# A change to a kernel

A Trainium2 kernel in raw Bass for eight cores. Each change is traced through the code before it is run; then its result is given, and at the end why.

## The reference

~~~python
import jax, jax.numpy as jnp
from jax import lax
import numpy as np
D_MODEL = 2048
BATCH = 1
SEQ = 8192
DEPTH = 1
EPS = 1e-6
MEM_LEN = 256
CHUNK = 128
A_GROUP_DIM = 128
A_GROUPS = D_MODEL // A_GROUP_DIM
A_WIDTH = A_GROUPS * A_GROUP_DIM
QK_NOPE = 128
QK_ROPE = 64
V_DIM = 128
MLA_HEADS = D_MODEL // V_DIM
Q_LORA = 512
KV_LORA = 512
MLA_WIDTH = MLA_HEADS * V_DIM
QK_DIM = QK_NOPE + QK_ROPE
ROPE_THETA = 10000.0
Q_BLOCK = 128
MEM_HEADS = 4
MEM_HEAD_DIM = D_MODEL // MEM_HEADS
MEM_WIDTH = MEM_HEADS * MEM_HEAD_DIM
N_BRANCH = 3
BRANCH_WIDTH = D_MODEL
IN_SIZES = (A_WIDTH, A_WIDTH, A_WIDTH,
            Q_LORA, KV_LORA, QK_ROPE, MLA_WIDTH,
            MEM_WIDTH, MEM_WIDTH)
IN_TOTAL = int(sum(IN_SIZES))
IN_SPLITS = [int(o) for o in np.cumsum(IN_SIZES)[:-1]]
kernel_name = "hybrid_gmlp_mla_memory_gated"
def rmsnorm(x, g):
    xf = x.astype(jnp.float32)
    xf = xf * lax.rsqrt(jnp.mean(xf * xf, axis=-1, keepdims=True) + EPS)
    return xf.astype(x.dtype) * g
def layernorm(x, g, b):
    xf = x.astype(jnp.float32)
    mu = jnp.mean(xf, axis=-1, keepdims=True)
    var = jnp.mean(jnp.square(xf - mu), axis=-1, keepdims=True)
    return ((xf - mu) * lax.rsqrt(var + EPS)).astype(x.dtype) * g + b
def rope_tables(positions):
    inv_freq = 1.0 / (ROPE_THETA ** (jnp.arange(0, QK_ROPE, 2, dtype=jnp.float32) / QK_ROPE))
    ang = positions.astype(jnp.float32)[..., None] * inv_freq
    return jnp.cos(ang), jnp.sin(ang)
def apply_rope(t, cos, sin):
    t1, t2 = jnp.split(t, 2, axis=-1)
    cos = cos.astype(t.dtype)
    sin = sin.astype(t.dtype)
    return jnp.concatenate([t1 * cos - t2 * sin, t2 * cos + t1 * sin], axis=-1)
def chunked_spatial_gating(u_raw, v_raw, ln_g, ln_b, w_s, b_s):
    B, S, _ = u_raw.shape
    u = jax.nn.gelu(u_raw)
    v = layernorm(jax.nn.gelu(v_raw), ln_g, ln_b)
    vc = v.reshape(B, S // CHUNK, CHUNK, A_GROUPS, A_GROUP_DIM)
    causal = jnp.tril(jnp.ones((CHUNK, CHUNK), dtype=w_s.dtype))
    ws = w_s * causal[None]
    sv = jnp.einsum('gts,bcsgd->bctgd', ws, vc) + b_s.T[None, None, :, :, None]
    return u * sv.reshape(B, S, A_WIDTH)
def latent_attention(c_q, c_kv, k_rope, cos, sin, q_norm_g, w_uq, kv_norm_g, w_ukv):
    B, S, _ = c_q.shape
    q = (rmsnorm(c_q, q_norm_g) @ w_uq).reshape(B, S, MLA_HEADS, QK_DIM)
    q_nope, q_pe = jnp.split(q, [QK_NOPE], axis=-1)
    q_pe = apply_rope(q_pe, cos[:, :, None, :], sin[:, :, None, :])
    q = jnp.concatenate([q_nope, q_pe], axis=-1)
    kv = (rmsnorm(c_kv, kv_norm_g) @ w_ukv).reshape(B, S, MLA_HEADS, QK_NOPE + V_DIM)
    k_nope, v = jnp.split(kv, [QK_NOPE], axis=-1)
    k_pe = apply_rope(k_rope, cos, sin)
    k_pe = jnp.broadcast_to(k_pe[:, :, None, :], (B, S, MLA_HEADS, QK_ROPE))
    k = jnp.concatenate([k_nope, k_pe], axis=-1)
    qh = q.transpose(0, 2, 1, 3)
    kh = k.transpose(0, 2, 1, 3)
    vh = v.transpose(0, 2, 1, 3)
    n_blk = S // Q_BLOCK
    q_blocks = qh.reshape(B, MLA_HEADS, n_blk, Q_BLOCK, QK_DIM).transpose(2, 0, 1, 3, 4)
    scale = QK_DIM ** -0.5
    key_pos = jnp.arange(S)
    def one_block(args):
        qi, bi = args
        s = jnp.einsum('bhqd,bhkd->bhqk', qi, kh).astype(jnp.float32) * scale
        q_pos = bi * Q_BLOCK + jnp.arange(Q_BLOCK)
        mask = key_pos[None, :] <= q_pos[:, None]
        s = jnp.where(mask[None, None], s, -1e30)
        p = jax.nn.softmax(s, axis=-1).astype(vh.dtype)
        return jnp.einsum('bhqk,bhkd->bhqd', p, vh)
    o = lax.map(one_block, (q_blocks, jnp.arange(n_blk)))
    return o.transpose(1, 0, 3, 2, 4).reshape(B, S, MLA_WIDTH)
def memory_attention(q_m, mem, mem_norm_g, w_mem_kv):
    B, S, _ = q_m.shape
    kv = rmsnorm(mem, mem_norm_g) @ w_mem_kv
    k_m, v_m = jnp.split(kv.reshape(B, MEM_LEN, 2, MEM_HEADS, MEM_HEAD_DIM), 2, axis=2)
    k_m, v_m = k_m[:, :, 0], v_m[:, :, 0]
    q = q_m.reshape(B, S, MEM_HEADS, MEM_HEAD_DIM)
    s = jnp.einsum('bshd,bmhd->bhsm', q, k_m).astype(jnp.float32) * (MEM_HEAD_DIM ** -0.5)
    p = jax.nn.softmax(s, axis=-1).astype(v_m.dtype)
    return jnp.einsum('bhsm,bmhd->bshd', p, v_m).reshape(B, S, MEM_WIDTH)
def hybrid_layer(x, mem, cos, sin, g_pre, w_in, a_ln_g, a_ln_b, a_w_s, a_b_s,
                 q_norm_g, w_uq, kv_norm_g, w_ukv, mem_norm_g, w_mem_kv,
                 w_gate, b_gate, w_branch, w_out, g_post):
    B, S, D = x.shape
    h = rmsnorm(x, g_pre)
    proj = h @ w_in
    u, v, z_a, c_q, c_kv, k_rope, z_b, q_m, z_m = jnp.split(proj, IN_SPLITS, axis=-1)
    y_a = chunked_spatial_gating(u, v, a_ln_g, a_ln_b, a_w_s, a_b_s) * jax.nn.silu(z_a)
    y_b = latent_attention(c_q, c_kv, k_rope, cos, sin, q_norm_g, w_uq, kv_norm_g, w_ukv) * jax.nn.silu(z_b)
    y_m = memory_attention(q_m, mem, mem_norm_g, w_mem_kv) * jax.nn.silu(z_m)
    y = jnp.stack([y_a, y_b, y_m], axis=2)
    p = jnp.einsum('bsnc,ncd->bsnd', y, w_branch)
    gates = jax.nn.sigmoid(h @ w_gate + b_gate).reshape(B, S, N_BRANCH, D)
    merged = jnp.sum(gates * p, axis=2)
    out = merged @ w_out
    return x + rmsnorm(out, g_post)
def setup_inputs(seed: int = 0) -> dict:
    key = jax.random.key(seed)
    ks = jax.random.split(key, 24)
    f32 = jnp.float32
    L, D = DEPTH, D_MODEL
    def w(k, shape, fan_in):
        return jax.random.normal(k, shape, f32) * (fan_in ** -0.5)
    def gain(k, shape):
        return 1.0 + 0.02 * jax.random.normal(k, shape, f32)
    def bias(k, shape):
        return 0.01 * jax.random.normal(k, shape, f32)
    return {
        "x": jax.random.normal(ks[0], (BATCH, SEQ, D), f32),
        "mem": jax.random.normal(ks[1], (BATCH, MEM_LEN, D), f32),
        "positions": jnp.broadcast_to(jnp.arange(SEQ, dtype=jnp.int32)[None], (BATCH, SEQ)),
        "g_pre": gain(ks[2], (L, D)),
        "w_in": w(ks[3], (L, D, IN_TOTAL), D),
        "a_ln_g": gain(ks[4], (L, A_WIDTH)),
        "a_ln_b": bias(ks[5], (L, A_WIDTH)),
        "a_w_s": w(ks[6], (L, A_GROUPS, CHUNK, CHUNK), CHUNK),
        "a_b_s": gain(ks[7], (L, A_GROUPS, CHUNK)),
        "q_norm_g": gain(ks[8], (L, Q_LORA)),
        "w_uq": w(ks[9], (L, Q_LORA, MLA_HEADS * QK_DIM), Q_LORA),
        "kv_norm_g": gain(ks[10], (L, KV_LORA)),
        "w_ukv": w(ks[11], (L, KV_LORA, MLA_HEADS * (QK_NOPE + V_DIM)), KV_LORA),
        "mem_norm_g": gain(ks[12], (L, D)),
        "w_mem_kv": w(ks[13], (L, D, 2 * MEM_WIDTH), D),
        "w_gate": w(ks[14], (L, D, N_BRANCH * D), D),
        "b_gate": bias(ks[15], (L, N_BRANCH * D)),
        "w_branch": w(ks[16], (L, N_BRANCH, BRANCH_WIDTH, D), BRANCH_WIDTH),
        "w_out": w(ks[17], (L, D, D), D),
        "g_post": gain(ks[18], (L, D)),
    }
def reference(x, mem, positions, g_pre, w_in, a_ln_g, a_ln_b, a_w_s, a_b_s,
              q_norm_g, w_uq, kv_norm_g, w_ukv, mem_norm_g, w_mem_kv,
              w_gate, b_gate, w_branch, w_out, g_post):
    cos, sin = rope_tables(positions)
    for l in range(DEPTH):
        x = hybrid_layer(x, mem, cos, sin, g_pre[l], w_in[l], a_ln_g[l], a_ln_b[l],
                         a_w_s[l], a_b_s[l], q_norm_g[l], w_uq[l], kv_norm_g[l], w_ukv[l],
                         mem_norm_g[l], w_mem_kv[l], w_gate[l], b_gate[l], w_branch[l],
                         w_out[l], g_post[l])
    return x
~~~

## The kernel

This version passes the check below. Parts that the changes do not touch are left out, as marked.

~~~python
import numpy as np
import concourse.bass as bass
import concourse.mybir as mybir
from concourse.bass_utils import run_bass_kernel_spmd
F32 = mybir.dt.float32
BF16 = mybir.dt.bfloat16
I32 = mybir.dt.int32
AF = mybir.ActivationFunctionType
ALU = mybir.AluOpType
AX = mybir.AxisListType
P = 128
S = 8192
D = 2048
NCORE = 8
TOK = 1024
EPS = 1e-6
PIECE = 2048
PAGE = 512
TWO_PI = float(2.0 * np.pi)
C1 = 6.28125
C2 = float(2.0 * np.pi - 6.28125)
PC = {}
# ... lines 23 to 26 left out
    PC[_name] = _n
    _n += _cnt
NPIECE = _n
SM_GPRE, SM_QNG, SM_KVG, SM_MEMG, SM_BGATE, SM_CST = 0, 16, 20, 24, 40, 88
SM_IF = 96
SM_N = 128
ROW_LNG, ROW_LNB, ROW_BS, ROW_GPOST = 0, 2048, 4096, 6144
def _fm_pieces(W):
    K, C = W.shape
    kc = K // P
    n = C // P
    t = W.reshape(kc, P, n, P).transpose(2, 1, 0, 3)
    if kc == 16:
        return np.ascontiguousarray(t).reshape(n, P, PIECE)
    raise ValueError
def _tm_pieces(W):
    K, C = W.shape
    g = C // 512
    t = W.reshape(4, 4, P, g, 512).transpose(3, 0, 2, 1, 4)
    return np.ascontiguousarray(t).reshape(g * 4, P, PIECE)
# ... lines 47 to 53 left out
    wu, wv, wza, wcq, wckv, wkr, wzb, wqm, wzm = [w_in[:, o[i]:o[i + 1]] for i in range(9)]
# ... lines 55 to 57 left out
    wcQ = np.ascontiguousarray(wcq.reshape(16, P, 512).transpose(1, 0, 2))
# ... lines 59 to 120 left out
class Sched:
    ENGS = ("pe", "act", "dve", "pool", "sp")
    def __init__(self):
        self.ops = []
        self.where = {}
    def place(self, name, *spans):
        pages = []
        for lo, n in spans:
            pages += [("pg", i) for i in range(lo // PAGE, (lo + n - 1) // PAGE + 1)]
        assert self.where.setdefault(name, tuple(pages)) == tuple(pages)
    def pages(self, names):
        out = {}
        for r in names:
            for q in self.where.get(r, (r,)):
                out[q] = None
        return tuple(out)
    def add(self, eng, fn, reads=(), writes=()):
        op = _Op()
        op.eng, op.fn, op.reads, op.writes = eng, fn, self.pages(reads), self.pages(writes)
        op.dma, op.key, op.ndma = False, None, 0
        op.idx = len(self.ops)
        self.ops.append(op)
        return op
    def dma(self, eng, fn, key, n, reads=(), writes=()):
        op = self.add(eng, fn, reads, writes)
        op.dma, op.key, op.ndma = True, key, n
        return op
# ... lines 148 to 219 left out
        def _(h):
            run("pe", h)
        @block.scalar
        def _(h):
            run("act", h)
        @block.vector
        def _(h):
            run("dve", h)
        @block.gpsimd
        def _(h):
            run("pool", h)
        @block.sync
        def _(h):
            run("sp", h)
def build():
# ... lines 235 to 254 left out
    sb = lambda name, shape, dtype: es.enter_context(nc.sbuf_tensor(name, shape, dtype))
    AR = sb("AR", [P, 205 * 512], BF16)
# ... lines 257 to 261 left out
    ps = es.enter_context(nc.psum_tensor("ps", [P, 8, 512], F32))
    sc = Sched()
    def v2(kb, n, dtype=BF16):
        o = int(kb * 512)
        a = AR[:, o:o + n * (1 if dtype == BF16 else 2)]
        return a if dtype == BF16 else a.bitcast(dtype)
    def v3(kb, a, b, dtype=BF16):
        return v2(kb, a * b, dtype).rearrange("p (a b) -> p a b", a=a)
    def place(name, kb, nkb):
        sc.place(name, (int(kb * 1024), int(nkb * 1024)))
    def pair(b):
        return ps[:, b:b + 2, :].rearrange("p b c -> p (b c)")
    def pregs(b, n=2):
        return tuple("ps%d" % (b + i) for i in range(n))
    def mm32(out_pair_b, w3, act3, h, ks):
        ins = None
        for k in ks:
            for half in range(2):
                ins = h.matmul(ps[:, out_pair_b + half, :], w3[:, k, :], act3(k)[:, half * 512:(half + 1) * 512],
                               start=(k == 0), stop=(k == 15))
        return ins
# ... lines 283 to 286 left out
    def load_piece(idx, dst_ap, region, key):
        def fn(h, sem, idx=idx, dst_ap=dst_ap):
            h.dma_start(out=dst_ap, in_=wts[idx]).then_inc(sem, 16)
        sc.dma("pool", fn, key, 1, writes=(region,))
    class WStream:
        def __init__(self, name, kbs, plist):
            self.name, self.plist = name, plist
            self.bufs = [v2(k, PIECE) for k in kbs]
            for i, k in enumerate(kbs):
                place((name, i), k, 4)
            self.issued = 0
            self.used = 0
        def _issue_upto(self, n):
            while self.issued < min(n, len(self.plist)):
                i = self.issued
                b = i % len(self.bufs)
                load_piece(self.plist[i], self.bufs[b], (self.name, b), "%s%d" % (self.name, b))
                self.issued += 1
        def next(self, held=0):
            i = self.used
            self._issue_upto(i + len(self.bufs) - held)
            self.used += 1
            b = i % len(self.bufs)
            return self.bufs[b], (self.name, b)
        def prefetch(self, n=None):
            self._issue_upto(self.used + (len(self.bufs) if n is None else n))
    cnt_ = {"eb": 0, "sb": 0, "pt": 0, "ob": 0, "mb": 0, "pp": 0, "sg": 0}
    def rot(name, n):
        v = cnt_[name] % n
        cnt_[name] += 1
        return v
# ... lines 318 to 323 left out
    wcq = v3(98, 16, 512)
# ... lines 325 to 344 left out
    CQN = ("cqn",)
# ... lines 346 to 356 left out
    def load_xa(u, parts):
        n, b = ORDER[u], u % 2
        per = 16 // parts
        for q in range(parts):
            def fn(h, sem, q=q):
                h.dma_start(out=v2(114 + 16 * b + 16 // parts * q, 512 * per), in_=xaT[n][:, q * per * 512:(q + 1) * per * 512]).then_inc(sem, 16)
            sc.dma("pool", fn, "xa%d_%d" % (b, q), 1, writes=(("xa", b, q),) if parts == 4 else tuple(("xa", b, r) for r in range(4)))
    ORDER = [1, 3, 0, 2, 5, 4, 7, 6, 9, 8, 11, 10, 13, 12, 15, 14]
    for q in range(4):
        def ld(h, sem, q=q):
            h.dma_start(out=wca[:, 4 * q:4 * q + 4, :], in_=wcA_d[:, 4 * q:4 * q + 4, :]).then_inc(sem, 16)
        sc.dma("pool", ld, "wcA%d" % q, 1, writes=(("wcA", q),))
        def ldx(h, sem, q=q):
            h.dma_start(out=v2(114 + 4 * q, 2048), in_=xaT[ORDER[0]][:, q * 2048:(q + 1) * 2048]).then_inc(sem, 16)
        sc.dma("pool", ldx, "xa0_%d" % q, 1, writes=(("xa", 0, q),))
    sc.dma("pool", lambda h, sem: h.dma_start(out=ident[:], in_=ident_d[:, :]).then_inc(sem, 16), "ident", 1, writes=("ident",))
    load_xa(1, 4)
    sc.dma("pool", lambda h, sem: h.dma_start(out=wcq[:, :, :], in_=wcQ_d[:, :, :]).then_inc(sem, 16), "wcQ", 1, writes=("wcQ",))
    def scale_w(ks, w_, reg):
        for k in ks:
            sc.add("dve", lambda h, k=k: h.tensor_scalar(out=w_[:, k, :], in0=w_[:, k, :], scalar1=small[:, SM_GPRE + k:SM_GPRE + k + 1],
                                                       scalar2=None, op0=ALU.mult), reads=(reg, "small"), writes=(reg,))
# ... lines 379 to 385 left out
        add = lambda *x, **y: ops.append(lambda: sc.add(*x, **y))
# ... lines 387 to 406 left out
    KPE = tuple(("kpe2", n) for n in range(16))
    v16 = lambda ap: ap.rearrange("p (n c) -> p n c", n=16)
    def ang_all(add, a, ra):
        for half in range(2):
            add("dve", lambda h, half=half: h.tensor_copy(out=stat[:, 192:224], in_=posi[:, half * 32:half * 32 + 32]), reads=("posi",), writes=("posf",))
            add("dve", lambda h, half=half: h.tensor_tensor(out=a[:, half * 1024:(half + 1) * 1024].rearrange("p (b f) -> p b f", f=32),
                                               in0=stat[:, 192:224].unsqueeze(2).broadcast_to([P, 32, 32]),
                                               in1=small[:, SM_IF:SM_IF + 32].unsqueeze(1).broadcast_to([P, 32, 32]), op=ALU.mult),
                reads=("posf", "small"), writes=(ra,))
# ... lines 416 to 422 left out
    def ang_own(add, a, ra):
        add("sp_dma", None)
        add("dve", lambda h: h.tensor_scalar(out=a, in0=scr[3][:, 0:1024].bitcast(I32), scalar1=invf, scalar2=None, op0=ALU.mult), reads=(("scr", 3), "small"), writes=(ra,))
# ... lines 426 to 431 left out
    XA = lambda b: tuple(("xa", b, q) for q in range(4))
    scale_cq = [True]
    NQ, NQ_ = 2, 2
# ... lines 435 to 450 left out
            def mm(h):
                ins = None
                for k in range(4 * q, 4 * q + 4):
                    xs = xt[:, k, b * 128:(b + 1) * 128]
                    if is_q:
                        ins = h.matmul(ps[:, bank, :], xs, wcq[:, k, :], start=(k == 0), stop=(k == 15))
                    else:
                        h.matmul(ps[:, bank, :], xs, wca[:, k, 0:512], start=(k == 0), stop=(k == 15))
                        ins = h.matmul(ps[:, kr, b * 64:(b + 1) * 64], xs, wca[:, k, 512:576],
                                       start=(k == 0 and (u >= NQ or b == 0)), stop=(k == 15), skip_group_check=(u < NQ))
                return ins
            sc.add("pe", mm, reads=(("xa", xb_, q), "wcQ" if is_q else ("wcA", q)), writes=pregs(bank, 1) + (() if is_q else pregs(kr, 1)))
        def lat_out(slot, bank):
            sc.add("dve", lambda h: h.tensor_copy(out=craw[:, slot, :], in_=ps[:, bank, :]), reads=pregs(bank, 1), writes=(("craw", slot),))
            sc.add("act", lambda h: h.activation(out=ckvn[:, 0, n * 512:(n + 1) * 512], in_=craw[:, slot, :], func=AF.Square, accum_out=ssq[:, slot:slot + 1]),
                   reads=(("craw", slot),), writes=(jk, sr))
# ... lines 467 to 492 left out
            def mm_bc(h):
                ins = None
                for k in range(16):
                    ins = h.matmul(ps[:, kr, 384:512], ones[:], sq[:, k, 0:128], start=(k == 0), stop=(k == 15))
                return ins
            sc.add("pe", mm_bc, reads=tuple(("sq", q) for q in range(4)) + ("ones",), writes=pregs(kr, 1))
        def mm_ms(h):
            ins = None
            for b in range(4):
                for k in range(16):
                    ins = h.matmul(ps[:, kr, 256 + b:257 + b], sq[:, k, b * 128:(b + 1) * 128], ones[:, 0:1], start=(k == 0), stop=(k == 15))
            return ins
# ... lines 505 to 529 left out
    def tile_tail(u):
# ... lines 531 to 537 left out
            def tr(h, i=i):
                ins = None
                for kk_ in range(2):
                    for b in range(4):
                        ins = h.transpose(tb[i][:, kk_ * 512 + b * 128:kk_ * 512 + (b + 1) * 128], cn[:, b, (2 * i + kk_) * 128:(2 * i + kk_ + 1) * 128], ident[:])
                return ins
            sc.add("pe", tr, reads=tuple(("cn", b) for b in range(4)) + ("ident",), writes=pregs(6 + i, 1))
        def trk(h):
            ins = None
            for b in range(4):
                ins = h.transpose(kt_[:, b * 128:(b + 1) * 128], kro[:, b, :, :].rearrange("p d c -> p (d c)"), ident[:])
            return ins
        sc.add("pe", trk, reads=("kro", "ident"), writes=pregs(kr, 1))
        for kk_ in range(2):
            sc.add("act", lambda h, kk_=kk_: h.activation(out=ckvn[:, kk_, tsl], in_=tb[0][:, kk_ * 512:(kk_ + 1) * 512], func=AF.Copy,
                                                         scale=small[:, SM_KVG + kk_:SM_KVG + kk_ + 1]), reads=pregs(6, 1) + ("small",), writes=(("ckvn", n),))
            sc.add("dve", lambda h, kk_=kk_: h.tensor_scalar(out=ckvn[:, 2 + kk_, tsl], in0=tb[1][:, kk_ * 512:(kk_ + 1) * 512],
                                                            scalar1=small[:, SM_KVG + 2 + kk_:SM_KVG + 3 + kk_], scalar2=None, op0=ALU.mult),
                   reads=pregs(7, 1) + ("small",), writes=(("ckvn", n),))
        sc.add("act", lambda h: h.activation(out=kpe2[:, tsl], in_=kt_[:, 0:512], func=AF.Copy), reads=pregs(kr, 1), writes=(("kpe2", n),))
        if own:
            j = n // 2
            bank = rot("mb", 4)
            qb = ps[:, bank, :].bitcast(BF16)
            def trq(h):
                ins = None
                for k in range(4):
                    ins = h.transpose(qb[:, k * 128:(k + 1) * 128], cn[:, 4, k * 128:(k + 1) * 128], ident[:])
                return ins
# ... lines 567 to 574 left out
        place(("kT", t), 80 + t, 1)
        sc.place(("vaug", t), (96 * 1024 + t * 4 * 258, 4 * 258))
    VAUG = tuple(("vaug", t) for t in range(16))
    yb = v3(113, 16, 1024)
    for h_ in range(16):
        place(("yb", h_), 113 + 2 * h_, 2)
    qn = [v2(145 + 2 * i, 1024) for i in range(2)]
    qr = [v2(149 + 2 * i, 1024) for i in range(2)]
    for i in range(2):
        for hf in range(2):
            place(("qn", i, 512 * hf), 145 + 2 * i + hf, 1)
            place(("qr", i, 512 * hf), 149 + 2 * i + hf, 1)
    pT = [v3(153 + 2 * i, 2, 512) for i in range(4)]
    for i in range(4):
        place(("pT", i), 153 + 2 * i, 2)
    maskb = v3(161, 8, 128)
    place("maskb", 161, 2)
    on = [v3(163 + i, 3, 128) for i in range(2)]
    for i in range(2):
        place(("on", i), 163 + i, 1)
    rcp = [stat[:, 96 + 4 * i:100 + 4 * i] for i in range(2)]
    QSC = float(192.0 ** -0.5)
    NHEAD = 16
    PASSES = ((0, 2), (3, 5), (6, 7))
    wsh = WStream("wh", (189, 193), [PC["head"] + h for h in range(16)])
    def head_weights():
        w, wr = wsh.next()
        return w.rearrange("p (k c) -> p k c", k=4), wr
    def steps_of(hd):
        out = []
        for pi, (ja, jb) in enumerate(PASSES):
            for G in range(jb + 1):
                jl = max(ja, G)
                n = (jb + 1 - jl) * 128
                m = 512 // n
                for p0 in range(0, 4, m):
                    out.append(dict(hd=hd, pi=pi, ja=ja, jb=jb, jl=jl, n=n, G=G, i=len(out),
                                    kes=[G * 8 + 2 * (p0 + q) for q in range(m)], last=False))
            out[-1]["last"] = True
        return out
    def rot(name, n):
        v = cnt_[name] % n
        cnt_[name] += 1
        return v
    def head_weights():
        w, wr = wsh.next()
        return w.rearrange("p (k c) -> p k c", k=4), wr
    def q_units(hd, wh, wr):
        units = []
        for half in range(2):
            hs = slice(half * 512, (half + 1) * 512)
            for kind in range(2):
                st = {}
                def part(ks, kind=kind, hs=hs, st=st):
                    if ks[0] == 0:
                        st["b"] = 4 + rot("eb", 2)
                    b = st["b"]
                    def fn(h, b=b):
                        ins = None
                        for k in ks:
                            ins = h.matmul(ps[:, b, :], wh[:, k, kind * 128:kind * 128 + 128], cqn[:, k, hs], start=(k == 0), stop=(k == 3))
                        return ins
                    sc.add("pe", fn, reads=(wr,) + CQN, writes=pregs(b, 1))
                    if ks[-1] != 3:
                        return
                    if kind == 0:
                        sc.add("dve", lambda h: h.tensor_scalar(out=qn[hd % 2][:, hs], in0=ps[:, b, :], scalar1=QSC, scalar2=None, op0=ALU.mult),
                               reads=pregs(b, 1), writes=(("qn", hd % 2, hs.start),))
                    else:
                        emit_qr(hd, hs, b)
                units.append(lambda part=part: part((0, 1)))
                units.append(lambda part=part: part((2, 3)))
        return units
    def emit_qr(hd, hs, b):
        sc.add("dve", lambda h: h.scalar_tensor_tensor(out=qr[hd % 2][:, hs], in0=ps[:, b, :], scalar=QSC, in1=Tq[:, hs], op0=ALU.mult, op1=ALU.mult),
               reads=pregs(b, 1) + ("Tq0", "Tq1"), writes=(("qr", hd % 2, hs.start),))
    def k_units(t, wh, wr):
        st = {}
        def part(ks):
            if ks[0] == 0:
                st["b"] = 4 + rot("eb", 2)
            b = st["b"]
            def fn(h):
                ins = None
                for k in ks:
                    ins = h.matmul(ps[:, b, :], wh[:, k, 256:384], ckvn[:, k, t * 512:(t + 1) * 512], start=(k == 0), stop=(k == 3))
                return ins
            sc.add("pe", fn, reads=(wr, ("ckvn", t)), writes=pregs(b, 1))
            if ks[-1] == 3:
                sc.add("dve", lambda h: h.tensor_copy(out=kT[:, t * 512:(t + 1) * 512], in_=ps[:, b, :]), reads=pregs(b, 1), writes=(("kT", t),))
        return [lambda: part((0, 1)), lambda: part((2, 3))]
    def v_units(t, wh, wr):
        st = {}
        def part(bis):
# ... lines 669 to 671 left out
            def fn(h):
                ins = None
                for bi in bis:
                    blk = t * 4 + bi
                    for k in range(4):
                        ins = h.matmul(ps[:, b, bi * 128:(bi + 1) * 128], ckvn[:, k, blk * 128:(blk + 1) * 128], wh[:, k, 384:512],
                                       start=(k == 0), stop=(k == 3))
                return ins
# ... lines 680 to 683 left out
        return [lambda: part((0, 1)), lambda: part((2, 3))]
    def tile_units(t, wh, wr):
        return k_units(t, wh, wr) + v_units(t, wh, wr)
    def emit_qk(s):
        sb = 2 * rot("sb", 2)
        s["sb"] = sb
        hd, n, G = s["hd"], s["n"], s["G"]
        c0, c1 = s["jl"] * 128, (s["jb"] + 1) * 128
        masked = G >= s["ja"]
        q_, r_ = qn[hd % 2], qr[hd % 2]
        def fn(h):
            for i, ke in enumerate(s["kes"]):
                for r in range(2):
                    kb = ke + r
                    h.matmul(ps[:, sb + r, i * n:(i + 1) * n], kT[:, kb * 128:(kb + 1) * 128], q_[:, c0:c1],
                             start=(i == 0), stop=False, skip_group_check=True)
            ins = None
            for i, ke in enumerate(s["kes"]):
                for r in range(2):
                    kb = ke + r
                    ins = h.matmul(ps[:, sb + r, i * n:(i + 1) * n], kpe2[:, kb * 128:(kb + 1) * 128],
                                   r_[:, c0:c1], start=False, stop=True, skip_group_check=True)
            return ins
        sc.add("pe", fn, reads=tuple(sorted({("kT", ke // 4) for ke in s["kes"]})) + tuple(sorted({("kpe2", ke // 4) for ke in s["kes"]}))
               + tuple(("qn", hd % 2, o) for o in (0, 512)) + tuple(("qr", hd % 2, o) for o in (0, 512)),
               writes=pregs(sb))
    def emit_exp(s):
        w = s["n"] * len(s["kes"])
        pt = rot("pt", 4)
        s["pt"] = pt
        sb = s["sb"]
        sc.add("act", lambda h: h.activation(out=pT[pt][:, :, 0:w], in_=ps[:, sb:sb + 2, 0:w], func=AF.Exp), reads=pregs(sb), writes=(("pT", pt),))
    def emit_min(s):
        if s["G"] < s["ja"]:
            return
        k0, m, n, pt = s["kes"][0] % 8, len(s["kes"]), s["n"], s["pt"]
        for r in range(2):
            ev = pT[pt][:, r, 0:m * n].rearrange("p (i c) -> p i c", c=n)[:, :, 0:128]
            mv = maskb.rearrange("p (i r) c -> p r i c", r=2)[:, r, k0 // 2:k0 // 2 + m, :]
            sc.add("dve", lambda h, ev=ev, mv=mv: h.tensor_tensor(out=ev, in0=ev, in1=mv, op=ALU.min), reads=(("pT", pt), "maskb"), writes=(("pT", pt),))
    def emit_pv(s):
        if s["i"] in first_of_pass:
            cnt_["cur"] = 6 + rot("ob", 2)
        ob = cnt_["cur"]
        pt, n = s["pt"], s["n"]
        def fn(h):
            ins = None
            for i, ke in enumerate(s["kes"]):
                for r in range(2):
                    kb = ke + r
                    for j in range(s["jl"], s["jb"] + 1):
                        o = (j - s["ja"]) * 129
                        ins = h.matmul(ps[:, ob, o:o + 129], pT[pt][:, r, i * n + (j - s["jl"]) * 128:i * n + (j - s["jl"] + 1) * 128],
                                       vaug[:, kb, :], start=(kb == 0 and j == s["ja"]), stop=(kb == 8 * j + 7), skip_group_check=True)
            return ins
        sc.add("pe", fn, reads=(("pT", pt),) + tuple(sorted({("vaug", ke // 4) for ke in s["kes"]})), writes=pregs(ob, 1))
        return ob
    def emit_final(s, ob):
        hd, ja, nj = s["hd"], s["ja"], s["jb"] + 1 - s["ja"]
        f = ob - 6
        ov = ps[:, ob, 0:nj * 129].rearrange("p (j c) -> p j c", c=129)
        sc.add("dve", lambda h: h.reciprocal(out=rcp[f][:, 0:nj], in_=ov[:, :, 128]), reads=pregs(ob, 1), writes=(("rcp", f),))
        for j in range(nj):
            sc.add("dve", lambda h, j=j: h.tensor_scalar(out=on[f][:, j, :], in0=ov[:, j, 0:128], scalar1=rcp[f][:, j:j + 1], scalar2=None, op0=ALU.mult),
                   reads=pregs(ob, 1) + (("rcp", f),), writes=(("on", f),))
        def tr():
            b = 4 + rot("eb", 2)
            tb = ps[:, b, :].bitcast(BF16)
            def fn(h):
                ins = None
                for j in range(nj):
                    ins = h.transpose(tb[:, j * 128:(j + 1) * 128], on[f][:, j, :], ident[:])
                return ins
            sc.add("pe", fn, reads=(("on", f), "ident"), writes=pregs(b, 1))
            sc.add("dve", lambda h: h.tensor_copy(out=yb[:, hd, ja * 128:(ja + nj) * 128], in_=tb[:, 0:nj * 128]), reads=pregs(b, 1), writes=(("yb", hd),))
        return tr
    for u in range(16):
        if u == 0:
            tile_main(0)
            scale_w(range(16), wcq, "wcQ")
            sc.dma("pool", lambda h, sem: h.dma_start(out=tri[:], in_=tri_d[:, :]).then_inc(sem, 16), "tri", 1, writes=("tri",))
        else:
            tile_main(u)
        if u + 2 < 16:
            load_xa(u + 2, 1)
        if u == 2:
            wsh.prefetch()
        if 1 <= u < 6:
            for op in qops[3 * (u - 1):3 * u]:
                op()
    sc.dma("pool", lambda h, sem: h.dma_start(out=v2(161, 1024), in_=mask_d[:, :]).then_inc(sem, 16), "mask", 1, writes=("maskb",))
    sc.add("dve", lambda h: h.memset(vaug[:, :, 128:129], 1.0), writes=VAUG)
    all_steps = []
    for hd in range(NHEAD):
        all_steps += steps_of(hd)
    per_head = len(all_steps) // NHEAD
    n_c = len([s for s in all_steps[:per_head] if s["pi"] == 2])
    n_ab = per_head - n_c
    first_of_pass = {s["i"] for q, s in enumerate(all_steps[:per_head]) if q == 0 or all_steps[q - 1]["last"]}
    wh0, wr0 = head_weights()
    for t in range(6):
        for u in tile_units(t, wh0, wr0):
            u()
        if t == 1:
            tile_tail(15)
            sc.add("act", lambda h: h.activation(out=rstd_o, in_=rstd_o, func=AF.Sqrt, bias=EPS, scale=1.0 / D), reads=("rstd_o",), writes=("rstd_o",))
    for u in q_units(0, wh0, wr0):
        u()
    rest = []
    for t in range(6, 16):
        rest += tile_units(t, wh0, wr0)
    fill, done, span_ = rest, 0, n_ab
    HT_KB = [165 + 2 * k for k in range(8)] + [2 * k for k in range(8)]
    hT = lambda k: v2(HT_KB[k], 1024)
    for k in range(16):
        place(("hT", k), HT_KB[k], 2)
    HT = tuple(("hT", k) for k in range(16))
    STG_KB = [32 + 4 * i for i in range(8)] + [137, 141]
    stg = [v2(kb, 1024, F32) for kb in STG_KB]
    for i in range(10):
        place(("stg", i), STG_KB[i], 4)
    def load_stg(k):
        i = 8 + k % 2 if k < 8 else k - 8
        sc.dma("sp", lambda h, sem: h.dma_start(out=stg[i], in_=xoT_d[:, k * 1024:(k + 1) * 1024]).then_inc(sem, 16), "stg%d" % i, 1, writes=(("stg", i),))
    def scale_stg(k):
        i = 8 + k % 2 if k < 8 else k - 8
        sc.add("dve", lambda h: h.scalar_tensor_tensor(out=hT(k), in0=stg[i], scalar=small[:, SM_GPRE + k:SM_GPRE + k + 1],
                                                     in1=rstd_o, op0=ALU.mult, op1=ALU.mult), reads=(("stg", i), "rstd_o", "small"), writes=(("hT", k),))
    MSC = float(512.0 ** -0.5)
    pl_z = []
    for c in range(16):
        pl_z.append(PC["zb"] + c)
        if c >= 4 and c < 12:
            pl_z += [PC["memk"] + 2 * (c - 4), PC["memk"] + 2 * (c - 4) + 1]
    pl_z += [q for c in range(16) for q in (PC["zm"] + c, PC["memv"] + c)]
    RING = (181, 185, 16, 20, 24, 28)
    wsz = WStream("wz", RING, pl_z)
    memn = v3(189, 16, 256)
    place("memn", 189, 8)
    msq = v3(64, 16, 256)
    place("msq", 64, 8)
    kmT = v3(72, 16, 256)
    place("kmT", 72, 8)
    vm = v3(80, 2, 2048)
    place("vm", 80, 8)
    Ah = [v3(88 + 8 * i, 16, 256) for i in range(2)]
    for i in range(2):
        for q in range(8):
            place(("Ah", i, q), 88 + 8 * i + q, 1)
    pm = v3(104, 2, 1024)
    for i in range(2):
        place(("pm", i), 104 + 2 * i, 2)
    rs = v2(108, 1024, F32)
    place("rs", 108, 4)
    zt = [v2(145 + 2 * i, 1024) for i in range(2)]
    tmpb = [v2(149 + 2 * i, 1024) for i in range(2)]
    for i in range(2):
        place(("zt", i), 145 + 2 * i, 2)
        place(("tmpb", i), 149 + 2 * i, 2)
    ym = v3(32, 16, 1024)
    for k in range(16):
        place(("ym", k), 32 + 2 * k, 2)
    pend = {}
    emit_qk(all_steps[0])
    emit_exp(all_steps[0])
    for g, s in enumerate(all_steps):
        i, hd = s["i"], s["hd"]
        if i == n_ab and hd + 1 < NHEAD:
            whn, wrn = head_weights()
            fill = q_units(hd + 1, whn, wrn)
            for t in range(6):
                fill += tile_units(t, whn, wrn)
            done, span_, base = 0, n_c, n_ab
        elif i == 0:
            if hd > 0:
                fill = []
                for t in range(6, 16):
                    fill += tile_units(t, whn, wrn)
            done, span_, base = 0, n_ab - 1, 0
        if hd == NHEAD - 1:
            if i == 0:
                wsz.prefetch(2)
            if i == n_ab:
                for k in range(8, 16):
                    load_stg(k)
                wsz.prefetch()
                sc.dma("pool", lambda h, sem: h.dma_start(out=v2(189, 4096), in_=memT[:, :]).then_inc(sem, 16), "memn", 1, writes=("memn",))
            if i >= n_ab + 5 and i - n_ab - 5 < 8:
                scale_stg(8 + i - n_ab - 5)
        if hd == 0 and i >= 4 and i < 12:
            sl = slice((i - 4) * 128, (i - 3) * 128)
            sc.add("dve", lambda h, sl=sl: h.reciprocal(out=rstd_o[:, sl], in_=rstd_o[:, sl]), reads=("rstd_o",), writes=("rstd_o",))
        if 1 <= hd < 9:
            if i == 0:
                load_stg(hd - 1)
            if i == n_ab:
                scale_stg(hd - 1)
        if g + 1 < len(all_steps):
            emit_qk(all_steps[g + 1])
            emit_exp(all_steps[g + 1])
        emit_min(s)
        goal = min(len(fill), -(-len(fill) * (i - base + 1) // span_))
        while done < goal:
            fill[done]()
            done += 1
        if i == per_head - 1:
            fill, done = [], 0
        if g in pend:
            pend.pop(g)()
        for s in ([all_steps[g - 1]] if g else []) + ([s] if g + 1 == len(all_steps) else []):
            ob = emit_pv(s)
            if s["last"]:
                pend[g + 2] = emit_final(s, ob)
    for g in sorted(pend):
        pend[g]()
    def next_pair():
        return 2 * rot("pp", 3)
    def single():
        return 6 + rot("sg", 2)
    def proj(ws, act3, act_regs, parts=(range(16),)):
        w, wr = ws.next()
        w3 = w.rearrange("p (k c) -> p k c", k=16)
        b = next_pair()
        for ks in parts:
            sc.add("pe", lambda h, ks=ks: mm32(b, w3, act3, h, ks), reads=(wr,) + tuple(act_regs[ks.start:ks.stop]), writes=pregs(b))
        return b
    def mem_k(c):
        w, wr = wsz.next()
        w3 = w.rearrange("p (k c) -> p k c", k=16)
        bank = single()
        def mm(h):
            ins = None
            for k in range(16):
                ins = h.matmul(ps[:, bank, 0:256], w3[:, k, :], memn[:, k, :], start=(k == 0), stop=(k == 15))
            return ins
        sc.add("pe", mm, reads=(wr, "memn"), writes=pregs(bank, 1))
        sc.add("act", lambda h: h.activation(out=kmT[:, c, :], in_=ps[:, bank, 0:256], func=AF.Copy), reads=pregs(bank, 1), writes=("kmT",))
    sc.add("dve", lambda h: h.tensor_tensor(out=msq, in0=memn, in1=memn, op=ALU.mult), reads=("memn",), writes=("msq",))
    for c in range(16):
        b = proj(wsz, hT, HT, (range(8), range(8, 12), range(12, 16)) if c == 0 else (range(16),))
        z = zt[c % 2]
        sc.add("act", lambda h, b=b, z=z: h.activation(out=z, in_=pair(b), func=AF.Silu), reads=pregs(b), writes=(("zt", c % 2),))
        sc.add("dve", lambda h, c=c, z=z: h.tensor_tensor(out=yb[:, c, :], in0=yb[:, c, :], in1=z, op=ALU.mult),
               reads=(("yb", c), ("zt", c % 2)), writes=(("yb", c),))
        if c == 0:
            bank = single()
            def mm_ssm(h, bank=bank):
                ins = None
                for k in range(16):
                    ins = h.matmul(ps[:, bank, 0:256], ones[:], msq[:, k, :], start=(k == 0), stop=(k == 15))
                return ins
            sc.add("pe", mm_ssm, reads=("msq", "ones"), writes=pregs(bank, 1))
            mtmp = v2(88, 256, F32)
            mrst = v2(89, 256, F32)
            sc.add("act", lambda h, bank=bank: h.activation(out=mtmp, in_=ps[:, bank, 0:256], func=AF.Sqrt, bias=EPS, scale=1.0 / D),
                   reads=pregs(bank, 1), writes=(("Ah", 0, 0),))
            sc.add("dve", lambda h: h.reciprocal(out=mrst, in_=mtmp), reads=(("Ah", 0, 0),), writes=(("Ah", 0, 1),))
            for k in range(16):
                sc.add("dve", lambda h, k=k: h.scalar_tensor_tensor(out=memn[:, k, :], in0=memn[:, k, :], scalar=small[:, SM_MEMG + k:SM_MEMG + k + 1],
                                                                  in1=mrst, op0=ALU.mult, op1=ALU.mult),
                       reads=("memn", ("Ah", 0, 1), "small"), writes=("memn",))
        if c >= 4 and c < 12:
            mem_k(2 * (c - 4))
            mem_k(2 * (c - 4) + 1)
    QRING = (153, 157, 161, 189, 193, 197)
    vbank = 6
    for c in range(16):
        b = proj(wsz, hT, HT)
        sc.add("act", lambda h, b=b, c=c: h.activation(out=ym[:, c, :], in_=pair(b), func=AF.Silu), reads=pregs(b), writes=(("ym", c),))
        grp, kq = c // 4, c % 4
        w, wr = wsz.next()
        w3 = w.rearrange("p (k c) -> p k c", k=4)
        def mm_vm(h, w3=w3, kq=kq):
            ins = None
            for mb in range(2):
                for kk in range(4):
                    ins = h.matmul(ps[:, 6 + mb, :], memn[:, kq * 4 + kk, mb * 128:(mb + 1) * 128], w3[:, kk, :],
                                   start=(kq == 0 and kk == 0), stop=(kq == 3 and kk == 3))
            return ins
        sc.add("pe", mm_vm, reads=(wr, "memn"), writes=pregs(6, 2))
        if kq == 3:
            for mb in range(2):
                sc.add("dve", lambda h, mb=mb, grp=grp: h.tensor_copy(out=vm[:, mb, grp * 512:(grp + 1) * 512], in_=ps[:, 6 + mb, :]),
                       reads=pregs(6 + mb, 1), writes=("vm",))
    wsq = WStream("wq", (153, 157, 161) + RING[0:6], [PC["qm"] + i for i in range(16)])
    wsq.prefetch()
    def absorb_units(hm):
        pcs = [wsq.next(q) for q in range(4)]
        units = []
        for q in range(8):
            def unit(q=q):
                bank = single()
                def mm(h):
                    ins = None
                    for i2 in range(2):
                        fi = 2 * q + i2
                        for dc in range(4):
                            ins = h.matmul(ps[:, bank, i2 * 256:(i2 + 1) * 256], pcs[dc][0][:, fi * 128:(fi + 1) * 128], kmT[:, hm * 4 + dc, :],
                                           start=(dc == 0), stop=(dc == 3))
                    return ins
                sc.add("pe", mm, reads=tuple(p_[1] for p_ in pcs) + ("kmT",), writes=pregs(bank, 1))
                dst = Ah[hm % 2][:, 2 * q:2 * q + 2, :].rearrange("p a b -> p (a b)")
                if q % 2:
                    sc.add("act", lambda h: h.activation(out=dst, in_=ps[:, bank, :], func=AF.Copy, scale=MSC), reads=pregs(bank, 1), writes=(("Ah", hm % 2, q),))
                else:
                    sc.add("dve", lambda h: h.tensor_scalar(out=dst, in0=ps[:, bank, :], scalar1=MSC, scalar2=None, op0=ALU.mult),
                           reads=pregs(bank, 1), writes=(("Ah", hm % 2, q),))
            units.append(unit)
        return units
    pms = [v3(104, 2, 1024), v3(197, 2, 1024)]
    for i in range(2):
        for mb in range(2):
            place(("pm", i, mb), (104, 197)[i] + 2 * mb, 2)
    def mem_scores(hm):
        A_, pm_ = Ah[hm % 2], pms[hm % 2]
        for mb in range(2):
            b = next_pair()
            def mm_sm(h, mb=mb, b=b):
                ins = None
                for k in range(16):
                    for half in range(2):
                        ins = h.matmul(ps[:, b + half, :], A_[:, k, mb * 128:(mb + 1) * 128], hT(k)[:, half * 512:(half + 1) * 512],
                                       start=(k == 0), stop=(k == 15))
                return ins
            sc.add("pe", mm_sm, reads=tuple(("Ah", hm % 2, q) for q in range(8)) + HT, writes=pregs(b))
            sc.add("act", lambda h, mb=mb, b=b: h.activation(out=pm_[:, mb, :], in_=pair(b), func=AF.Exp), reads=pregs(b), writes=(("pm", hm % 2, mb),))
    def mem_sums(hm, units):
        pm_ = pms[hm % 2]
        b = next_pair()
        def mm_rs(h):
            ins = None
            for half in range(2):
                for mb in range(2):
                    ins = h.matmul(ps[:, b + half, :], ones[:], pm_[:, mb, half * 512:(half + 1) * 512], start=(mb == 0), stop=(mb == 1))
            return ins
        sc.add("pe", mm_rs, reads=(("pm", hm % 2, 0), ("pm", hm % 2, 1), "ones"), writes=pregs(b))
        for q in range(4):
            sl = slice(q * 256, q * 256 + 256)
            sc.add("dve", lambda h, sl=sl: h.reciprocal(out=rs[:, sl], in_=pair(b)[:, sl]), reads=pregs(b), writes=("rs",))
            for un in units[2 * q:2 * q + 2]:
                un()
    def mem_values(hm):
        pm_ = pms[hm % 2]
        for dc in range(4):
            c = hm * 4 + dc
            b = next_pair()
            t_ = tmpb[dc % 2]
            def mm_ym(h, c=c, b=b):
                ins = None
                for half in range(2):
                    for mb in range(2):
                        ins = h.matmul(ps[:, b + half, :], vm[:, mb, c * 128:(c + 1) * 128], pm_[:, mb, half * 512:(half + 1) * 512],
                                       start=(mb == 0), stop=(mb == 1))
                return ins
            sc.add("pe", mm_ym, reads=(("pm", hm % 2, 0), ("pm", hm % 2, 1), "vm"), writes=pregs(b))
            sc.add("dve", lambda h, b=b, t_=t_: h.tensor_tensor(out=t_, in0=pair(b), in1=rs, op=ALU.mult), reads=pregs(b) + ("rs",), writes=(("tmpb", dc % 2),))
            sc.add("dve", lambda h, c=c, t_=t_: h.tensor_tensor(out=ym[:, c, :], in0=ym[:, c, :], in1=t_, op=ALU.mult),
                   reads=(("ym", c), ("tmpb", dc % 2)), writes=(("ym", c),))
    for un in absorb_units(0):
        un()
    mem_scores(0)
    for un in absorb_units(1):
        un()
    for hm in range(4):
        mem_sums(hm, absorb_units(hm + 2) if hm < 2 else [])
        if hm < 3:
            mem_scores(hm + 1)
        mem_values(hm)
    vg = v3(64, 8, 2048)
    for j in range(8):
        for g in range(4):
            place(("vg", j, g), 64 + 4 * j + g, 1)
    YA_KB = (153, 189, 197, 96)
    yag = [v3(k, 4, 1024) for k in YA_KB]
    ya = lambda c: yag[c // 4][:, c % 4, :]
    for c in range(16):
        place(("ya", c), YA_KB[c // 4] + 2 * (c % 4), 2)
    lnt = [v2(104 + 2 * i, 512, F32) for i in range(4)]
    for i in range(4):
        place(("lnt", i), 104 + 2 * i, 2)
    bsb = [v2(161 + 2 * i, 512, F32) for i in range(2)]
# ... lines 1065 to 1071 left out
    mvs = bst[:, 192:208].rearrange("p (j t) -> p j t", t=2)
    pl_a = [PC["v"] + i for i in range(16)] + [PC["u"] + c for c in range(16)] + [PC["za"] + c for c in range(16)]
    wsa = WStream("wa", RING, pl_a)
    wsa.prefetch()
    sc.dma("pool", lambda h, sem: h.dma_start(out=v2(149, 2048), in_=wsT_d[:, :]).then_inc(sem, 16), "wsTb", 1, writes=("wsTb",))
    for grp in range(4):
        for kq in range(4):
            w, wr = wsa.next()
            w3 = w.rearrange("p (k c) -> p k c", k=4)
            for j in range(8):
                def mm_vt(h, w3=w3, kq=kq, j=j):
                    ins = None
                    for kk in range(4):
                        ins = h.matmul(ps[:, j, :], hT(kq * 4 + kk)[:, j * 128:(j + 1) * 128], w3[:, kk, :],
                                       start=(kq == 0 and kk == 0), stop=(kq == 3 and kk == 3))
                    return ins
# ... lines 1088 to 1100 left out
    def ld_row(dst, off, key, region):
        sc.dma("sp", lambda h, sem: h.dma_start(out=dst, in_=rows_d[0:1, off:off + 512].to_broadcast([P, 512])).then_inc(sem, 16), key, 1, writes=(region,))
# ... lines 1103 to 1105 left out
        def ld():
            ld_row(lnt[i], ROW_LNG + 512 * g, "lnt%d" % i, ("lnt", i))
            ld_row(lnt[i + 1], ROW_LNB + 512 * g, "lnt%d" % (i + 1), ("lnt", i + 1))
        for j in range(8):
            def unit(j=j):
                if j == 0:
                    ld()
                vs = vg[:, j, g * 512:(g + 1) * 512]
                sc.add("dve", lambda h: h.scalar_tensor_tensor(out=vs, in0=vs, scalar=mvs[:, j, 0:1], in1=lnt[i], op0=ALU.subtract, op1=ALU.mult),
                       reads=(("vg", j, g), "bst", ("lnt", i)), writes=(("vg", j, g),))
                sc.add("dve", lambda h: h.scalar_tensor_tensor(out=vs, in0=vs, scalar=mvs[:, j, 1:2], in1=lnt[i + 1], op0=ALU.mult, op1=ALU.add),
                       reads=(("vg", j, g), "bst", ("lnt", i + 1)), writes=(("vg", j, g),))
# ... lines 1118 to 1131 left out
            def mm(h):
                ins = None
                for gi in range(4):
                    g = gq * 4 + gi
                    ins = h.matmul(ps[:, bank, gi * 128:(gi + 1) * 128], vg[:, j, g * 128:(g + 1) * 128], wsTb[:, g, :], start=True, stop=True)
                return ins
# ... lines 1138 to 1167 left out
    NORD = (1, 2, 0)
# ... lines 1169 to 1175 left out
    for c in range(16):
        for q, n in enumerate(NORD):
# ... lines 1178 to 1191 left out
            b2 = next_pair()
            def mm_b(h, b2=b2, w3=w3, yfn=yfn):
                ins = None
                for k in range(16):
                    for half in range(2):
                        ins = h.matmul(ps[:, b2 + half, :], w3[:, k, :], yfn(k)[:, half * 512:(half + 1) * 512], start=(k == 0), stop=(k == 15))
                return ins
# ... lines 1199 to 1212 left out
    WO_KB = [0, 4, 8, 12, 165, 169, 173, 177]
# ... lines 1214 to 1219 left out
    NY = 4
    XO_KB = (121, 129, 189, 197)
    YO_KB = (137, 96, 104, 145)
# ... lines 1223 to 1236 left out
    MG = tuple(("mg", c) for c in range(16))
    def load_xob(j):
        sc.dma("sp", lambda h, sem: h.dma_start(out=xob[j % NY], in_=xo_d[j * 128:(j + 1) * 128, :]).then_inc(sem, 16),
               "xob%d" % (j % NY), 1, writes=(("xob", j % NY),))
    def out_mm(j, grp, bank):
        def mm(h):
            ins = None
            for k in range(16):
                ins = h.matmul(ps[:, bank, :], mg(k)[:, j * 128:(j + 1) * 128], wop[grp * 4 + k // 4][0].rearrange("p (k c) -> p k c", k=4)[:, k % 4, :],
                               start=(k == 0), stop=(k == 15))
            return ins
        sc.add("pe", mm, reads=MG + tuple(wop[grp * 4 + q][1] for q in range(4)), writes=pregs(bank, 1))
# ... lines 1249 to 1251 left out
    for grp in range(2):
# ... lines 1253 to 1288 left out
    for i, s in enumerate(sem_names):
        sems[s] = es.enter_context(nc.semaphore("s%d" % i))
# ... lines 1291 to 1295 left out
def kernel(**inputs):
    per_core = prep_inputs(inputs)
    nc = build()
    in_maps = [d for _, d in per_core]
    res = run_bass_kernel_spmd(nc, in_maps, core_ids=list(range(NCORE)))
    out = np.zeros((1, S, D), np.float32)
    for (idx, _), r in zip(per_core, res.results):
        out[0, idx] = r["y"]
    return out
~~~

## The check

Each version is built for the chip and then run in the instruction-level simulator with its race detector on. The run must end, and the outputs must be finite and agree with the reference within bounds. A version can fail by a data race, a semaphore race, a deadlock, NaN or inf, wrong values, a read of memory that it has not written, or a refusal by the build. The simulator fills memory that was never written with NaN and refuses most reads of bytes that still belong to an earlier tile.

## Change 1, to the kernel above

~~~diff
--- before.py
+++ after.py
@@ -587,6 +587,8 @@
     pT = [v3(153 + 2 * i, 2, 512) for i in range(4)]
     for i in range(4):
         place(("pT", i), 153 + 2 * i, 2)
+    rt1 = v2(143, 512, F32)
+    place("rt1", 143, 2)
     maskb = v3(161, 8, 128)
     place("maskb", 161, 2)
     on = [v3(163 + i, 3, 128) for i in range(2)]
@@ -747,7 +749,7 @@
             sc.add("dve", lambda h, j=j: h.tensor_scalar(out=on[f][:, j, :], in0=ov[:, j, 0:128], scalar1=rcp[f][:, j:j + 1], scalar2=None, op0=ALU.mult),
                    reads=pregs(ob, 1) + (("rcp", f),), writes=(("on", f),))
         def tr():
-            b = 4 + rot("eb", 2)
+            b = ob
             tb = ps[:, b, :].bitcast(BF16)
             def fn(h):
                 ins = None
@@ -760,12 +762,13 @@
     for u in range(16):
         if u == 0:
             tile_main(0)
-            scale_w(range(16), wcq, "wcQ")
             sc.dma("pool", lambda h, sem: h.dma_start(out=tri[:], in_=tri_d[:, :]).then_inc(sem, 16), "tri", 1, writes=("tri",))
         else:
             tile_main(u)
         if u + 2 < 16:
             load_xa(u + 2, 1)
+        if u == 1:
+            scale_w(range(16), wcq, "wcQ")
         if u == 2:
             wsh.prefetch()
         if 1 <= u < 6:
@@ -815,9 +818,11 @@
         pl_z.append(PC["zb"] + c)
         if c >= 4 and c < 12:
             pl_z += [PC["memk"] + 2 * (c - 4), PC["memk"] + 2 * (c - 4) + 1]
-    pl_z += [q for c in range(16) for q in (PC["zm"] + c, PC["memv"] + c)]
+    for i in range(8):
+        pl_z += [PC["zm"] + i, PC["memv"] + 2 * i, PC["memv"] + 2 * i + 1]
+    pl_z += [PC["qm"] + i for i in range(16)] + [PC["zm"] + 8 + i for i in range(8)]
     RING = (181, 185, 16, 20, 24, 28)
-    wsz = WStream("wz", RING, pl_z)
+    wsz = WStream("wz", RING + (153, 157, 161), pl_z)
     memn = v3(189, 16, 256)
     place("memn", 189, 8)
     msq = v3(64, 16, 256)
@@ -843,6 +848,12 @@
     ym = v3(32, 16, 1024)
     for k in range(16):
         place(("ym", k), 32 + 2 * k, 2)
+    def mixed(hd, wh, wr):
+        a = q_units(hd, wh, wr)
+        out = []
+        for t in range(6):
+            out += tile_units(t, wh, wr) + a[2 * t:2 * t + 2]
+        return out
     pend = {}
     emit_qk(all_steps[0])
     emit_exp(all_steps[0])
@@ -850,9 +861,7 @@
         i, hd = s["i"], s["hd"]
         if i == n_ab and hd + 1 < NHEAD:
             whn, wrn = head_weights()
-            fill = q_units(hd + 1, whn, wrn)
-            for t in range(6):
-                fill += tile_units(t, whn, wrn)
+            fill = mixed(hd + 1, whn, wrn)
             done, span_, base = 0, n_c, n_ab
         elif i == 0:
             if hd > 0:
@@ -947,13 +956,14 @@
             mem_k(2 * (c - 4) + 1)
     QRING = (153, 157, 161, 189, 193, 197)
     vbank = 6
-    for c in range(16):
+    def gate_m(c):
         b = proj(wsz, hT, HT)
-        sc.add("act", lambda h, b=b, c=c: h.activation(out=ym[:, c, :], in_=pair(b), func=AF.Silu), reads=pregs(b), writes=(("ym", c),))
+        sc.add("act", lambda h: h.activation(out=ym[:, c, :], in_=pair(b), func=AF.Silu), reads=pregs(b), writes=(("ym", c),))
+    def mem_v(c):
         grp, kq = c // 4, c % 4
         w, wr = wsz.next()
         w3 = w.rearrange("p (k c) -> p k c", k=4)
-        def mm_vm(h, w3=w3, kq=kq):
+        def mm_vm(h):
             ins = None
             for mb in range(2):
                 for kk in range(4):
@@ -963,10 +973,13 @@
         sc.add("pe", mm_vm, reads=(wr, "memn"), writes=pregs(6, 2))
         if kq == 3:
             for mb in range(2):
-                sc.add("dve", lambda h, mb=mb, grp=grp: h.tensor_copy(out=vm[:, mb, grp * 512:(grp + 1) * 512], in_=ps[:, 6 + mb, :]),
+                sc.add("dve", lambda h, mb=mb: h.tensor_copy(out=vm[:, mb, grp * 512:(grp + 1) * 512], in_=ps[:, 6 + mb, :]),
                        reads=pregs(6 + mb, 1), writes=("vm",))
-    wsq = WStream("wq", (153, 157, 161) + RING[0:6], [PC["qm"] + i for i in range(16)])
-    wsq.prefetch()
+    for c in range(8):
+        mem_v(2 * c)
+        gate_m(c)
+        mem_v(2 * c + 1)
+    wsq = wsz
     def absorb_units(hm):
         pcs = [wsq.next(q) for q in range(4)]
         units = []
@@ -1046,6 +1059,9 @@
         un()
     for hm in range(4):
         mem_sums(hm, absorb_units(hm + 2) if hm < 2 else [])
+        if hm >= 2:
+            for c in range(4 * hm, 4 * hm + 4):
+                gate_m(c)
         if hm < 3:
             mem_scores(hm + 1)
         mem_values(hm)
~~~

### Trace

1. Hunks in order.
 - `rt1 = v2(143, 512, F32)`, placed at KB 143, 2 KB; no printed reader.
 - `tr()` uses `b = ob` (PSUM bank 6 or 7) instead of bank 4 or 5.
 - `scale_w(range(16), wcq, "wcQ")` moves from after `tile_main(0)` to after `tile_main(1)`.
 - `pl_z` has a new tail: zm, memv, memv eight times, then 16 qm, then 8 zm. The `wsz` ring grows from 6 to 9 slots, adding KB 153, 157 and 161.
 - `mixed` interleaves q units with tile units in the fill list.
 - `gate_m` and `mem_v` replace the old loop; `wsq = wsz`.
 - `gate_m(8..15)` runs inside the `hm` loop for `hm >= 2`.

2. `rt1`: KB 143 to 145 lies in yb 15 (113+30) and in stg 9 (141 to 145). No printed op reads or writes the name, so no bytes move. Whether a left-out body uses a variable of that name is not shown.

3. Transpose into `ob`. Does it hit a live accumulator? Step counts per pass: pass 0 has 4+2+1 = 7, pass 1 has 16+2+1 = 19, pass 2 has 7*2+1 = 15, so 41 per head. A pass whose last step is index L gets its PV at iteration L+1, and its transpose at L+3. The same bank is opened again two passes on, at least 7 steps after L. The transpose reads `("on", f)`, written from the bank by DVE, and declares `pregs(b, 1)`. The next use opens with `start=(kb == 0 and j == s["ja"])`. Output is 3*128 bf16 = 768 bytes, in one bank. The bank is free when used.

4. `scale_w` later. ORDER begins 1, 3, 0, 2. Which tiles take the q path lies in the left-out part of `tile_main`; the printed `NQ = 2` and the order suit a first q tile at u = 2, and nothing printed contradicts that. The wcQ register orders the DVE scaling after the DMA.

5. `mixed`: `q_units` gives 2*2*2 = 8 units. For t = 0..3 the slices `a[2*t:2*t+2]` take all 8; t = 4, 5 take none. Each pair is the two halves of one accumulation, kept adjacent. `st["b"]` alternates over banks 4 and 5, and each pair finishes before its bank is retaken. The count is 24+8 = 32 units, as before. They finish by `i == per_head - 1`. However, `emit_qk(all_steps[g + 1])` at that iteration precedes the last fills. With span 15, goal at i-base = 13 is ceil(32*14/15) = 30, and the q units end at position 4*4+8 = 24. qn and qr are complete in time, and kT for tile 0 too.

6. The ring of `wsz`. Slots 0..8 sit at 181, 185, 16, 20, 24, 28, 153, 157, 161. When are the new three filled? In head 15, `wsz.prefetch(2)` at i = 0 fills slots 0 and 1. At `i == n_ab` (26) `wsz.prefetch()` calls `_issue_upto(0 + 9)`, so pieces 2..8 are all issued there. Slots 6, 7 and 8 cover KB 153 to 165. What lives there: pT 0..3 at 153 to 161, `maskb` at 161 to 163, `on` at 163 to 165. Pass 2 of head 15 still has steps 26 to 40 to run.

7. Does the scheduler defend this? `place` maps names to pages, so the load is ordered after earlier readers and before later ones in program order. That avoids a race, but later ops simply see, or overwrite, the new bytes.
 - Steps after i = 26 still call `emit_exp`, which writes `pT[pt]` with pt = index % 4. These overwrite pieces 6 and 7 in slots 6 and 7 after the load.
 - `emit_min` reads `maskb` for G >= 6, i.e. the last three steps, with `ALU.min`. The bytes are now a weight piece, so head 15 blocks 6 and 7 get wrong probabilities.
 - `emit_final` writes `on` over half of slot 8.
 There is no reload: `issued` is already 9.

8. Which pieces are lost? `pl_z` begins zb0, zb1, zb2, zb3, zb4, memk0, memk1, zb5, memk2. Piece 6 = memk1, piece 7 = zb5, piece 8 = memk2. Last writers of slot 6: total steps 656, so step 655 uses pT 3, 654 pT 2, 653 pT 1 and 652 pT 0. Step 652 is G = 5, unmasked, with w = 256*2 = 512 columns in both rows: raw exp values fill all 2 KB of pT 0. pT 1 (653, G = 6) keeps half its columns as raw exps.

9. Size of the damage. Scores there are of order 1, so exp values have rms about 2.7, against memk weights of about 2048**-0.5 = 0.022. `mem_k(1)` sums 2048 rows against normalised memn: kmT chunk 1 rises to about sqrt(1024)*2.7, near 90 or more, where 1 is normal. Chunk 1 belongs to memory head 0 (`hm * 4 + dc`). With q entries of order 1 over 128 dims, the score is about sqrt(128)*90*512**-0.5, or 45. `mem_scores(0)` applies `AF.Exp` with no maximum subtracted. Over 1024*256 scores many exceed 88, the fp32 limit, so `pm` holds inf. `mem_sums` then gives an inf sum, the reciprocal is 0, and `pair(b) * rs` is inf*0 = NaN. That spreads through ym and w_branch into the output.

10. Order of consumption, a second question: `pl_z` gives zm_i, memv_2i, memv_2i+1, while the loop calls `mem_v(2 * c)`, `gate_m(c)`, `mem_v(2 * c + 1)`. So `mem_v(0)` takes zm0 and `gate_m(0)` takes memv0. Middle trip c = 4 swaps likewise. Only odd memv pieces match. The two kinds even have different layouts (k=4 against k=16). Every ym gate 0..7 and all of vm are wrong, though finite.

11. The rest of the stream: 24 consumed, then 16 qm by `absorb_units`, then 8 zm in `hm` 2 and 3. `next(q)` with held q limits issue to i + 9 - q, so the first held slot is not reloaded. `gate_m(8..15)` writes ym before `mem_values(2)` and `mem_values(3)` multiply it. Slot 8 at 161 to 165 and `pms[1]` at 197 do not overlap. Banks 0..5 from `next_pair` suffice, with declared registers.

12. Deadlock or race: every dependency points back in program order, and DMA keys are one per slot. The bodies of `finalize` and `run` are left out; nothing printed makes a cycle. The swap in step 10 and the mask loss in step 7 are certain wrong values. The overwritten memk1 piece is equally certain, comes earlier in the memory branch, and its size drives an unshifted exp to overflow. Forecast: the check is expected to stop on inf or NaN; plain wrong values are the alternative if the score magnitude were far smaller than estimated.

Verdict before the run: it produces NaN or inf (chance of passing: 2 in 100).

### Result

The version produced NaN or inf.

~~~text
NonfiniteError: dt.float32@ps_set:[[4096, 128], [1, 1024]]_acted has 5526 nonfinite elements, 4.21600341796875%
~~~

## Trying a fix

Steps 6 to 9 found it: 5526 nonfinite of 128*1024 activated elements (4.216%) fits `mem_scores`' Exp. Slots 6 to 8 must fill after head 15. Step 10's order needs mending too. Step 5 missed that `mixed` likely rewrites `("vaug", 0)` at i = 27, before step 26's PV.

~~~diff
--- before.py
+++ after.py
@@ -820,5 +820,5 @@
             pl_z += [PC["memk"] + 2 * (c - 4), PC["memk"] + 2 * (c - 4) + 1]
     for i in range(8):
-        pl_z += [PC["zm"] + i, PC["memv"] + 2 * i, PC["memv"] + 2 * i + 1]
+        pl_z += [PC["memv"] + 2 * i, PC["zm"] + i, PC["memv"] + 2 * i + 1]
     pl_z += [PC["qm"] + i for i in range(16)] + [PC["zm"] + 8 + i for i in range(8)]
     RING = (181, 185, 16, 20, 24, 28)
@@ -853,5 +853,5 @@
         out = []
         for t in range(6):
-            out += tile_units(t, wh, wr) + a[2 * t:2 * t + 2]
+            out += a[4 * t:4 * t + 4] + tile_units(t, wh, wr)
         return out
     pend = {}
@@ -876,5 +876,5 @@
                 for k in range(8, 16):
                     load_stg(k)
-                wsz.prefetch()
+                wsz.prefetch(6)
                 sc.dma("pool", lambda h, sem: h.dma_start(out=v2(189, 4096), in_=memT[:, :]).then_inc(sem, 16), "memn", 1, writes=("memn",))
             if i >= n_ab + 5 and i - n_ab - 5 < 8:
~~~

Pieces 6 to 8 are issued by the first `next()` after head 15's last transpose, and the list matches the calls. Four q units before tile 0 put its seventh and eighth units at i = 28 or later, after the PV at i = 27; q ends at unit 12. All 32 units and nine slots stay. The left-out use of `wcq`, whose scaling moved, remains the main risk. Chance of passing: 87 in 100.

The patched version passed the check.

The pass confirms the cured stop and a piece order within bounds; it was not run on a chip. Given up: slots 6 to 8 load after attention, and q units now mix only with tiles 0 and 1. No run tested a hunk alone: the `mixed` hunk rests on left-out lines 680 to 683 for the copy into `("vaug", 0)`, so that hazard is unproven. By the printed code it could also be mended by putting `emit_pv` ahead of the fills (not run).

## Why change 1 failed

The rule comes from the code: page tracking orders accesses as they are emitted and does not preserve a loaded piece that a later op overwrites, nor old data that a later op still wants. Before the change `wsz` had six slots, none in KB 153 to 165, and the `wsq` ring that used those bytes was filled after attention.

The swapped zm and memv pieces are a separate fault. `next()` returns whatever piece stands next in `pl_z`, so the list must follow the calls. The old loop called `proj` first and took its memv piece after it, as the old list did.

By the same rule, a fill unit that writes `vaug` must be emitted after the last `emit_pv` that needs the old tile. The old list put eight q units first, which left tile 0's V units at 11 and 12, long after that PV. No run shows this one.

A chip would be harmed by the early load: the code order itself destroys the weights (not run).

The trace in hindsight. The forecast of NaN or inf was right, and steps 6, 7 and 9 decided it. The 4.2 percent share fits step 9's estimate, which was rough.

Step 7, "over half of slot 8", is too large: the two finals write 768 and 512 bytes, 1280 of 4096. Step 7 also missed that the PV of steps 640 and 641, emitted after the load, reads weight bytes from `pT` 0 and 1, so block 5 is wrong as well.

Step 10's swap is a real second fault by the code, and the stop hid it. Step 5 checked when `qn`, `qr` and `kT` become ready, but not whether the interleaved V units overwrite a tile still to be read. The patched version moves them, but its pass does not show that the old places did harm. Steps 2 and 4 leaned on left-out lines; the pass raises no objection to either.

To carry over. When a weight ring gains slots in memory that an earlier phase still uses, recount what every `prefetch` and `next()` emitted before that phase ends now issues, and match the piece list to the order of `next()` calls; dependency tracking by page orders the writes but does not keep the loaded piece. When fill work is reordered, check what it overwrites as well as when it is ready.
